# A change to a kernel

A Trainium2 kernel in raw Bass. Each change is traced through the code before it is run; then its result is given, and at the end why.

## The inputs

From the reference program:

~~~python
D_MODEL = 1024
BATCH = 1
SEQ = 2048
DEPTH = 2
CHUNK = 64
HEAD_DIM = 64
RMS_EPS = 1e-6
ATTN_SCALE = HEAD_DIM ** -0.5
A_HEADS = 4
A_V_DIM = 2 * HEAD_DIM
A_QK = A_HEADS * 2 * HEAD_DIM
A_WIDTH = A_HEADS * A_V_DIM
A_Q_BLOCK = 128
B_HEADS = 8
B_KV_HEADS = 2
B_GROUP = B_HEADS // B_KV_HEADS
B_WIDTH = B_HEADS * HEAD_DIM
B_KV = B_KV_HEADS * HEAD_DIM
WINDOW = 128
WINDOW_CHUNKS = WINDOW // CHUNK
T5_BUCKETS = 32
T5_MAX_DIST = 128
C_HEADS = 16
C_WIDTH = C_HEADS * HEAD_DIM
C_LEFT_CHUNKS = 8
C_BAND = (C_LEFT_CHUNKS + 1) * CHUNK
C_REL_CLIP = 128
EVEN_SIZES = (A_QK, A_QK, A_WIDTH, A_WIDTH, B_WIDTH, B_KV, B_KV, B_WIDTH)
EVEN_IN = 2 * A_QK + 2 * A_WIDTH + 2 * B_WIDTH + 2 * B_KV
EVEN_OUT = A_WIDTH + B_WIDTH
ODD_IN = 4 * C_WIDTH
N_EVEN = (DEPTH + 1) // 2
N_ODD = DEPTH // 2
kernel_name = 'chunk_causal_hybrid_diffattn_swa_chunkattn'
_drawn_inputs = setup_inputs
def setup_inputs(seed: int = 0) -> dict:
    key = jax.random.key(seed)
    ks = jax.random.split(key, 12)
    def nrm(k, shape, scale):
        return jax.random.normal(k, shape, jnp.float32) * scale
    return {
        'x': nrm(ks[0], (BATCH, SEQ, D_MODEL), 1.0),
        'norm_g': 1.0 + nrm(ks[1], (DEPTH, D_MODEL), 0.02),
        'final_g': 1.0 + nrm(ks[2], (D_MODEL,), 0.02),
        't5_table': nrm(ks[3], (T5_BUCKETS, A_HEADS + B_HEADS), 0.2),
        'w_in_even': nrm(ks[4], (N_EVEN, D_MODEL, EVEN_IN), D_MODEL ** -0.5),
        'w_out_even': nrm(ks[5], (N_EVEN, EVEN_OUT, D_MODEL), EVEN_OUT ** -0.5),
        'lam_params': nrm(ks[6], (N_EVEN, 4, HEAD_DIM), 0.1),
        'subln_g': 1.0 + nrm(ks[7], (N_EVEN, A_V_DIM), 0.02),
        'sinks': nrm(ks[8], (N_EVEN, B_HEADS), 0.5),
        'w_in_odd': nrm(ks[9], (N_ODD, D_MODEL, ODD_IN), D_MODEL ** -0.5),
        'w_out_odd': nrm(ks[10], (N_ODD, C_WIDTH, D_MODEL), C_WIDTH ** -0.5),
        'c_rel_bias': nrm(ks[11], (N_ODD, C_HEADS, 2 * C_REL_CLIP + 1), 0.2),
    }
def setup_inputs(seed=0):
    import zlib
    import numpy as np
    out = dict(_drawn_inputs(seed))
    spreads = {}
    factors = {'norm_g': 4.019, 'final_g': 7.758, 'subln_g': 8.0, 'sinks': 64.0, 'c_rel_bias': 7.612}
    for name, (base, spread) in spreads.items():
        noise = np.random.default_rng([zlib.crc32(name.encode()), seed]).standard_normal(out[name].shape)
        drawn = base * np.exp(spread * noise) if base else spread * noise
        out[name] = jnp.asarray(drawn.astype(out[name].dtype))
    for name, factor in factors.items():
        out[name] = (out[name] * factor).astype(out[name].dtype)
    return out
~~~

## The kernel

This version passes the check below. Parts that the changes do not touch are left out, as marked.

~~~python
from contextlib import ExitStack
import concourse.bass as bass
from concourse import mybir
F32 = mybir.dt.float32
F32R = mybir.dt.float32r
ALU = mybir.AluOpType
ACT = mybir.ActivationFunctionType
AX = mybir.AxisListType
P = 128
SEQ, D = 2048, 1024
KC = D // P
TILES = SEQ // P
BLK = 512
NBLK = SEQ // BLK
TPB = BLK // P
# ... lines 16 to 18 left out
A_HEADS, B_HEADS, B_GROUP, C_HEADS = 4, 8, 4, 16
# ... lines 20 to 24 left out
NEAR = 2 * P
REL = 383
ROW = 384
SLAB = 256
# ... lines 29 to 46 left out
def sharpen(nc, link, inv, mean, work):
    link(nc.vector.tensor_tensor(work, inv, inv, ALU.mult))
    link(nc.vector.tensor_tensor(work, work, mean, ALU.mult))
    link(nc.vector.tensor_scalar(work, work, -0.5, 1.5, ALU.mult, ALU.add))
    link(nc.vector.tensor_tensor(inv, inv, work, ALU.mult))
class Stage:
    def __init__(self, nc, ctx, name, before=None):
        self.nc, self.ctx, self.name, self.before = nc, ctx, name, before
        self.semaphores = []
    def clear_before(self, eng):
        for sem in self.before.semaphores if self.before else []:
            eng.sem_clear(sem)
    def sb(self, name, shape, dt=F32):
        return self.ctx.enter_context(self.nc.sbuf_tensor(f"{self.name}_{name}", shape, dt))
    def ps(self, name, shape):
        return self.ctx.enter_context(self.nc.psum_tensor(f"{self.name}_{name}", shape, F32))
    def sem(self, name):
        self.semaphores.append(self.ctx.enter_context(self.nc.semaphore(f"{self.name}_{name}")))
        return self.semaphores[-1]
    def sems(self, name, n):
        return [self.sem(f"{name}{i}") for i in range(n)]
def project(nc, before, name, keep, x_dram, g_dram, w_dram, w_loaded, blocks, slabs, scr, held, ahead, src=None, ready=None):
    with ExitStack() as ctx:
        st = Stage(nc, ctx, name, before)
        norm = g_dram is not None
# ... lines 72 to 77 stand in the diff
        a_hi, a_lo = places[0:7], places[7:14]
        w_hi = st.sb("w_hi", [P, 7, HK, P], F32R)
        w_lo = st.sb("w_lo", [P, 7, HK, P], F32R)
        raws = [st.sb("w_raw0", [P, KC * SLAB]) if ready is None else ready.w, st.sb("w_raw1", [P, KC * SLAB])]
# ... lines 82 to 84 left out
        hi_out = st.sb("hi_out", [P, 2, HT], F32R)
        lo_out = st.sb("lo_out", [P, 2, HT], F32R)
        full_out = st.sb("full_out", [P, 2, HT])
        first_sum, near_sum, far_sum = (st.sb(x, [P, HT]) for x in ("first_sum", "near_sum", "far_sum"))
        XS = 4
        x_sb = st.sb("x", [P, XS if ready is None else 2, D])
        x_buf = [x_sb[:, i, :] for i in range(XS)] if ready is None else [ready.x[:, 0, :], ready.x[:, 1, :], x_sb[:, 0, :], x_sb[:, 1, :]]
        g_sb = st.sb("g", [P, D])
# ... lines 93 to 95 left out
        acc_ps = st.ps("acc", [P, 6, HT])
        acc = [acc_ps[:, i, :] for i in range(6)]
        g_loaded = st.sem("g_loaded")
        x_loaded = st.sems("x_loaded", XS) if ready is None else ready.x_loaded
        sq_done, mean_done, root_done, inv_done, xn_done, xn_stored = (
            st.sem(x) for x in ("sq_done", "mean_done", "root_done", "inv_done", "xn_done", "xn_stored"))
        x_turned, cast, split, dve_sums, pool_sums = (st.sem(x) for x in ("x_turned", "cast", "split", "dve_sums", "pool_sums"))
        lent_loaded, laid_loaded = st.sem("lent_loaded"), st.sem("laid_loaded")
        half_loaded = {o: st.sem(f"half_loaded{o}") for o in ("a11", "a12", "a21", "a22")}
        w_cast, w_made, w_lent = st.sem("w_cast"), st.sem("w_made"), st.sem("w_lent")
        mm_done, copied, taken, act_done, dve_done, v_turned = (
            st.sem(x) for x in ("mm_done", "copied", "taken", "act_done", "dve_done", "v_turned"))
        stored_a, stored_b = st.sems("stored_a", 2), st.sems("stored_b", 2)
        if norm:
# ... lines 110 to 119 left out
            tables_loaded, rows_stored, rows_spread = st.sem("tables_loaded"), st.sem("rows_stored"), st.sem("rows_spread")
            ident_set, rows_set, chain, dots_set, exps_set = (st.sem(x) for x in ("ident_set", "rows_set", "chain", "dots_set", "exps_set"))
        qh, ql, gt = scr["qh"], scr["ql"], scr["gt"]
# ... lines 123 to 125 left out
        N = len(slabs)
        G = PASSES * N
# ... lines 128 to 134 left out
        LENT, LAID = (4, 5), (6, 7)
# ... lines 136 to 157 left out
        def halves_of(q):
            b = 2 * q if q < 3 * PAIRS // 2 else 2 * (q - 2)
            second, first = tile_at(b), tile_at(b + 1)
# ... lines 161 to 197 left out
        def block_of(n):
# ... lines 199 to 201 left out
            return blocks[2 * slabs[s] + cols], p * 2 * HT + rows * HT
        kinds = [block_of(n)[0][0] for n in range(4 * G)]
        seconds = [sum(k != "v" for k in kinds[:n]) for n in range(4 * G + 1)]
        vs = [n for n in range(4 * G) if kinds[n] == "v"]
        v_index = {n: i for i, n in enumerate(vs)}
        V = len(vs) // PASSES
# ... lines 208 to 213 stand in the diff
            return 6 * (n // 4) + TAKEN[n % 4]
        def quarters(e):
            r = raw[e % 2]
# ... lines 217 to 220 left out
        block = ctx.enter_context(nc.Block())
        @block.gpsimd
        def _(pool):
            st.clear_before(pool)
            def load_weights(e):
                first = slabs[e % N] * SLAB
                pool.dma_start(raw[e % 2], w_v[:, :, first:first + SLAB]).then_inc(w_loaded[e % 2], 16)
# ... lines 228 to 321 left out
            for sem in stored_a + stored_b:
                pool.wait_ge(sem, 16 * 2 * N)
            for free, load in ahead.loads():
                pool.wait_ge(mm_done, 7 * (G - 1) + free)
                load(pool)
        @block.sync
        def _(sp):
            def load_tile(b):
# ... lines 330 to 333 left out
                sem = lent_loaded if b in LENT else laid_loaded if b in LAID else x_loaded[slot_of(b)]
                sp.dma_start(tile_at(b), (x_v if b < 2 * PAIRS else xn_v)[tile_of(b)]).then_inc(sem, 16)
# ... lines 336 to 365 left out
            def store_rows():
                sp.wait_ge(rows_set, 3)
                for r, row in enumerate((row_a, row_b, row_c)):
                    sp.dma_start(scr[("row_a", "row_b", "row_c")[r]], row).then_inc(rows_stored, 16)
            def spread_row(r):
                sp.wait_ge(rows_stored, 48)
                one = scr[("row_a", "row_b", "row_c")[r]][0:1, 0:1]
                heads = (A_HEADS, B_HEADS, C_HEADS)[r]
                rows = bass.AP(tensor=one.tensor, offset=one.offset, ap=[[REL, heads], [0, P], [1, REL]])
                sp.dma_start(scr[("skew_a", "skew_b", "skew_c")[r]][:, :, 0:REL], rows).then_inc(rows_spread, 16)
            def store(n):
                (kind, factor, dest, at), first = block_of(n)
                buf, halves = n % 2, (stored_a[n % 2], stored_b[n % 2])
                if kind == "qk":
                    sp.wait_ge(act_done, n + 1)
                    sp.dma_start(qh[at:at + P, first:first + HT], hi_out[:, buf, :].bitcast(F32)).then_inc(stored_a[buf], 16)
                    sp.wait_ge(dve_done, seconds[n + 1])
# ... lines 383 to 391 stand in the diff
                    for part, sem in enumerate(halves):
                        if dest == "v0_a":
                            token = first + part * 2 * P
                            sp.dma_start(scr[dest][token:token + 2 * P, at:at + P].rearrange("(t p) c -> p t c", p=P),
                                         values[:, 2 * part:2 * part + 2, :]).then_inc(sem, 16)
                        else:
                            sp.dma_start(scr[dest][at // HD + part][:, first // P:first // P + TPB, :],
                                         values[:, :, part * HD:(part + 1) * HD]).then_inc(sem, 16)
# ... lines 400 to 404 left out
            for e in range(G):
# ... lines 406 to 418 left out
                    store(n)
                if norm and p == 1 and s == 0:
                    load_tables()
                if norm and p == 1 and s == 6:
# ... lines 423 to 430 stand in the diff
        def _(act):
            def square(b, t, junk):
                arrived(act, b)
                place = x_buf[b[1] % XS] if isinstance(b, tuple) else tile_at(b)
# ... lines 435 to 455 left out
            def cast_weights(e, k):
                if e >= G:
# ... lines 458 to 463 left out
                nc.scalar.activation(w_hi[:, k, :, :], w_source(e, k), ACT.Copy).then_inc(w_cast, 1)
            def leave(n):
                (kind, factor, dest, at), first = block_of(n)
                buf = n % 2
# ... lines 468 to 474 stand in the diff
                    act.wait_ge(v_turned, v_index[n] + 1)
                    nc.scalar.activation(hi_out[:, buf, :].bitcast(F32), turned[v_index[n] % 2][:, :, :].rearrange("p t c -> p (t c)"), ACT.Copy).then_inc(act_done, 1)
                    return
                act.wait_ge(taken, taken_at(n))
                if kind == "qk":
                    nc.scalar.activation(hi_out[:, buf, :], full_out[:, buf, :], ACT.Copy, scale=factor).then_inc(act_done, 1)
                else:
                    nc.scalar.activation(lo_out[:, buf, :].bitcast(F32), full_out[:, buf, :], ACT.Sigmoid).then_inc(act_done, 1)
# ... lines 483 to 587 left out
        def _(dve):
# ... lines 589 to 685 left out
            def fill_row(row, tab, heads, part):
                runs = t5_runs()
                cut = (len(runs) + 1) // 2
                for start, length, b in (runs[:cut], runs[cut:])[part]:
                    last = nc.vector.tensor_copy(row[:, start:start + length], tab[:, b:b + 1].to_broadcast([heads, length]))
                chained(last)
            def fill_first():
                dve.wait_ge(tables_loaded, 96)
                chained(nc.vector.tensor_tensor(prod, lam_sb[:, 0:4:2, :], lam_sb[:, 1:4:2, :], ALU.mult))
                nc.vector.reduce_sum(dots, prod, AX.X).then_inc(dots_set, 1)
            def fill_last():
# ... lines 697 to 699 left out
                nc.vector.tensor_scalar(row_a, row_a, tab_a[:, far:far + 1], -1.0, ALU.subtract, ALU.mult).then_inc(rows_set, 1)
                nc.vector.tensor_scalar(row_b, row_b, -1.0, None, ALU.mult).then_inc(rows_set, 1)
                nc.vector.tensor_scalar(row_c, row_c, tab_c[:, 0:1], -1.0, ALU.subtract, ALU.mult).then_inc(rows_set, 1)
                chained(nc.vector.tensor_scalar(keep["sink"][:, :], keep["sink"][:, :], -1.0, None, ALU.mult))
                nc.vector.tensor_scalar(keep["sub_g"][:, :], sub_g, 1.0 - LAM_INIT, None, ALU.mult)
# ... lines 705 to 707 left out
            def room(n):
                if n < 2:
                    return
                if kinds[n - 2] == "v":
                    dve.wait_ge(v_turned, v_index[n - 2] + 1)
                else:
                    dve.wait_ge(dve_done, seconds[n - 1])
            def second(n):
                (kind, factor, dest, at), first = block_of(n)
                buf = n % 2
                if kind == "v":
                    return
                dve.wait_ge(act_done, n + 1)
                if kind == "qk":
# ... lines 722 to 728 stand in the diff
            if norm:
                for q in range(PAIRS):
                    mean_pair(q)
                    invert_pair(q)
# ... lines 733 to 748 left out
            nc.vector.tensor_copy(full_out[:, 0, :], x[:, :]).then_inc(taken, 1)
# ... lines 750 to 754 left out
            nc.vector.tensor_tensor(full_out[:, 1, :], z[:, :], far_sum[:, :], ALU.add).then_inc(taken, 1)
# ... lines 756 to 761 left out
            nc.vector.tensor_tensor(full_out[:, 0, :], w[:, :], far_sum[:, :], ALU.add).then_inc(taken, 1)
# ... lines 763 to 767 left out
            nc.vector.tensor_tensor(full_out[:, 1, :], z[:, :], near_sum[:, :], ALU.add).then_inc(taken, 1)
            second(3)
            for e in range(1, G):
# ... lines 771 to 799 left out
                nc.vector.tensor_copy(full_out[:, n % 2, :], x[:, :]).then_inc(taken, 1)
# ... lines 801 to 813 left out
                nc.vector.tensor_tensor(full_out[:, (n + 1) % 2, :], z[:, :], far_sum[:, :], ALU.add).then_inc(taken, 1)
# ... lines 815 to 854 left out
        def _(pe):
            def turn(q, o):
# ... lines 857 to 859 left out
                bank, source = bank_of(q, o), operand_of(q, o)
# ... lines 861 to 952 left out
            for e in range(1, G):
                product(e, 0)
                if e >= 1 and kinds[4 * e - 1] == "v":
# ... lines 956 to 962 left out
                if kinds[4 * e] == "v":
# ... lines 964 to 968 left out
                if kinds[4 * e + 1] == "v":
# ... lines 970 to 972 left out
                    turn_early(S4)
                if kinds[4 * e + 2] == "v":
                    turn_values(4 * e + 2)
        return st
# ... lines 977 to 985 stand in the diff
        eng.dma_start(self.low[rows, slots, cols].bitcast(F32), source).then_inc(self.loaded, 16)
    def keys(self, eng):
        for part, rows in (("qh", slice(0, HD)), ("ql", slice(HD, P))):
            self.load(eng, part, A_W, rows, slice(0, 2))
    def queries(self, eng):
        for part, near, far in (("qh", slice(0, HD), slice(HD, P)), ("ql", slice(HD, P), slice(0, HD))):
            self.load(eng, part, 0, near, slice(2, 6, 2))
            self.load(eng, part, 0, far, slice(3, 6, 2))
    def loads(self):
        return [(2, self.keys), (6, self.queries)]
# ... lines 996 to 1004 stand in the diff
                eng.dma_start(self.whole[:, slot, 0:self.COLS].bitcast(F32), self.scr[part][row:row + P, 0:self.COLS]).then_inc(self.loaded, 16)
    def loads(self):
        return [(4, self.both)]
def skewed(rows, first, heads):
    one = rows[first:first + 1, 0:1, P - 1:P]
    return bass.AP(tensor=one.tensor, offset=one.offset, ap=[[ROW - 1, P], [P * ROW, heads], [1, NEAR]])
def diff_attn(nc, before, keep, scr, ssq, share, after, ahead):
    with ExitStack() as ctx:
        st = Stage(nc, ctx, "a", before)
# ... lines 1014 to 1019 left out
        PART = 2 * BLK
        bias_z = st.sb("bias", [P, NEAR + A_HEADS * PART])
        zeros = bias_z[:, 0:PART]
        bias = bias_z[:, NEAR:NEAR + A_HEADS * PART].rearrange("p (h j) -> p h j", h=A_HEADS)
# ... lines 1024 to 1027 left out
        out_t = st.sb("out_t", [P, 2, BLK])
# ... lines 1029 to 1040 left out
        bias_loaded, mask_set, chain = (st.sem(x) for x in ("bias_loaded", "mask_set", "chain"))
        qk_done, moved, exp_done, diff_done, turned_done, prob_t_done, pv_done, out_done, sq_done = (
            st.sem(x) for x in ("qk_done", "moved", "exp_done", "diff_done", "turned_done", "prob_t_done", "pv_done", "out_done", "sq_done"))
        out_turned, out_left = (st.sem(x) for x in ("out_turned", "out_left"))
        stored = st.sems("stored", 2)
        LOADS = 13
        steps = [(h, i) for h in range(A_HEADS) for i in range(TILES)]
        G = len(steps)
        parts = {}
        part = 0
# ... lines 1051 to 1068 left out
        block = ctx.enter_context(nc.Block())
        def load_map(eng, h, m, n):
            cols = slice(n * BLK, (n + 1) * BLK)
            b, loaded = h % 2, head_loaded[h % 2][n]
            q_at = (2 * h + m) * HD
            k_at = A_W + q_at
            for part_, at, other in ((scr["qh"], 0, HD), (scr["ql"], HD, 0)):
                eng.dma_start(k_sb[b][m][at:at + HD, cols].bitcast(F32), part_[k_at:k_at + HD, cols]).then_inc(loaded, 16)
                eng.dma_start(q_sb[b][m][0][at:at + HD, cols].bitcast(F32), part_[q_at:q_at + HD, cols]).then_inc(loaded, 16)
                eng.dma_start(q_sb[b][m][1][other:other + HD, cols].bitcast(F32), part_[q_at:q_at + HD, cols]).then_inc(loaded, 16)
        @block.sync
        def _(sp):
            def load(h):
                b = h % 2
                for n in range(NBLK):
                    cols = slice(n * BLK, (n + 1) * BLK)
# ... lines 1085 to 1092 left out
            for n in range(G // TPB):
                h, r = divmod(n, NBLK)
                sp.wait_ge(out_left, n + 1)
                sp.dma_start(scr["ot"][h * P:(h + 1) * P, r * BLK:(r + 1) * BLK], out_t[:, n % 2, :]).then_inc(stored[n % 2], 16)
                if r == NBLK - 1 and h + 2 < A_HEADS:
                    sp.wait_ge(pv_done, TILES * (h + 1))
# ... lines 1099 to 1104 stand in the diff
        @block.gpsimd
        def _(pool):
            nc.gpsimd.memset(bias[:, 0, PART - TPB * P:PART - NEAR], 0.0).then_inc(mask_set, 1)
            pool.wait_ge(bias_loaded, 16)
            nc.gpsimd.memset(bias[0:HD, 0, PART - HD:PART], MASKED).then_inc(mask_set, 1)
            nc.gpsimd.memset(bias_z[:, 0:NEAR], 0.0).then_inc(mask_set, 1)
            nc.gpsimd.memset(bias[:, 0, 0:PART - TPB * P], 0.0).then_inc(mask_set, 1)
            nc.gpsimd.memset(bias[:, 1:A_HEADS, 0:PART - NEAR], 0.0).then_inc(mask_set, 1)
            pool.wait_ge(bias_loaded, 32)
            nc.gpsimd.memset(bias[0:HD, 1:A_HEADS, PART - HD:PART], MASKED).then_inc(mask_set, 1)
# ... lines 1115 to 1120 stand in the diff
            def qk(g, m, x):
                h, i = steps[g]
                if x >= len(parts[g, m]):
                    return
                if g == 0 and m == 0 and x == 0:
                    pe.wait_ge(ahead.loaded, ahead.LOADED)
                elif m == 0 and x == 0 and i % TPB == 0:
                    pe.wait_ge(head_loaded[h % 2][i // TPB], 16 * LOADS * (h // 2 + 1) - (ahead.SPARED if h % 2 == 0 and i == 0 else 0))
# ... lines 1129 to 1131 left out
                for first in range(0, tiles, TPB):
                    some = min(TPB, tiles - first)
                    for s in range(2):
                        q = q_sb[h % 2][m][s][:, i * P:(i + 1) * P]
                        last = nc.tensor.matmul(logits[n % RING][:, first * P:(first + some) * P], q,
                                                k_sb[h % 2][m][:, (at + first) * P:(at + first + some) * P], start=s == 0, stop=s == 1)
                last.then_inc(qk_done, 1)
            left = [0, 0]
            def by_halves(source, t, cols):
                for r in range(2):
                    rows = slice(r * HD, (r + 1) * HD)
                    last = nc.tensor.transpose(turned[:, r, t * HD:(t + 1) * HD], source[rows, cols], keep["ident"][rows, rows])
# ... lines 1144 to 1195 left out
        def _(dve):
# ... lines 1197 to 1218 left out
            def difference(g):
# ... lines 1220 to 1224 left out
                for n, at, tiles in diffs[g]:
                    cols = slice(at * P, (at + tiles) * P)
                    nc.vector.scalar_tensor_tensor(out=prob[0][g % 3][:, cols], in0=prob[1][g % 2][:, cols], scalar=ratio[:, 0:1],
                                                   in1=prob[0][g % 3][:, cols], op0=ALU.mult, op1=ALU.add).then_inc(diff_done, 1)
            def output(g):
# ... lines 1230 to 1233 left out
                nc.vector.tensor_scalar(out[:, g % SLOTS, :], o_ps[g % 2][:, :], inv_sum[:, g % 8, 0:1], None, ALU.mult).then_inc(out_done, 1)
# ... lines 1235 to 1248 left out
        def _(act):
            def exponentials(g, m):
# ... lines 1251 to 1254 left out
                nc.scalar.activation(p, p, ACT.Exp, bias=neg_max[:, j:j + 1], scale=-1.0, accum_out=row_sum[:, g % 2, m:m + 1]).then_inc(exp_done, 1)
# ... lines 1256 to 1263 left out
            def out_leaves(n):
                act.wait_ge(out_turned, n + 1)
                if n >= 2:
                    act.wait_ge(stored[n % 2], 16 * (n // 2))
# ... lines 1268 to 1275 left out
            act.dma_start(bias[:, 0:1, PART - NEAR:PART], skewed(scr["skew_a"], 0, 1)).then_inc(bias_loaded, 16)
            act.dma_start(v_sb[0][:, 0:TPB, :], scr["v0_a"][0:BLK, 0:P].rearrange("(t p) c -> p t c", p=P)).then_inc(head_loaded[0][0], 16)
            for g in range(G + 5):
                if 2 <= g < G + 2:
                    leave(g - 2, 0)
                if g < G:
                    exponentials(g, 0)
                if g == 0:
                    act.wait_ge(bias_loaded, 16)
                    act.dma_start(bias[:, 1:A_HEADS, PART - NEAR:PART], skewed(scr["skew_a"], 1, A_HEADS - 1)).then_inc(bias_loaded, 16)
                if 2 <= g < G + 2:
# ... lines 1287 to 1289 left out
                if g < G:
                    exponentials(g, 1)
                if 4 <= g < G + 4:
                    squares(g - 4)
        return st
# ... lines 1295 to 1303 stand in the diff
    def load_keys(self, sp, b, loaded):
        for x, part in enumerate((self.scr["qh"], self.scr["ql"])):
            for at in (0, HD):
                row = 3 * A_W + b * HD
                sp.dma_start(self.share[4 * b + 2 + x][at:at + HD, :].bitcast(F32), part[row:row + HD, :]).then_inc(loaded, 16)
    def load(self, sp):
        self.load_keys(sp, 0, self.loaded)
        for b in range(2):
            for x, part in enumerate((self.scr["qh"], self.scr["ql"])):
                row = 2 * A_W + b * P
                sp.dma_start(self.share[4 * b + x].bitcast(F32), part[row:row + P, :]).then_inc(self.loaded, 16)
        sp.dma_start(self.v_sb, self.scr["v0_b"].rearrange("h p t d -> p h t d")).then_inc(self.loaded, 16)
    def load_more(self, sp):
        self.load_keys(sp, 1, self.keys_loaded)
    def fill_bias(self, pool):
        nc, bias, masked = self.nc, self.bias, self.masked
        pool.dma_start(bias[:, :, 0:NEAR], skewed(self.scr["skew_b"], 0, B_HEADS)).then_inc(self.bias_loaded, 16)
        pool.wait_ge(self.bias_loaded, 16)
        nc.gpsimd.memset(bias[0:HD, :, NEAR - HD:NEAR], MASKED).then_inc(masked, 1)
        pool.wait_ge(masked, 1)
        nc.gpsimd.memset(bias[0:HD, :, 0:HD], MASKED).then_inc(masked, 1)
        pool.wait_ge(masked, 2)
        nc.gpsimd.memset(bias[HD:P, :, 0:P], MASKED).then_inc(masked, 1)
        pool.wait_ge(masked, 3)
class SecondReady:
    def __init__(self, nc, ctx, w_dram, w_loaded):
        self.x = ctx.enter_context(nc.sbuf_tensor("ready_x", [P, 2, D], F32, side="right"))
        self.w = ctx.enter_context(nc.sbuf_tensor("ready_w", [P, KC * SLAB], F32, side="right"))
        self.x_loaded = [ctx.enter_context(nc.semaphore(f"ready_x{i}")) for i in range(4)]
        self.w_v, self.w_loaded = w_dram.rearrange("(c p) n -> p c n", p=P), w_loaded
    def load_tiles(self, sp, tiles):
        for b, t in enumerate((TPB, 0)):
# ... lines 1336 to 1338 left out
class OutputReady:
    def __init__(self, nc, ctx, name, scr, heads, blocks):
        def sb(what, shape):
            return ctx.enter_context(nc.sbuf_tensor(f"{name}_{what}", shape, F32, side="right"))
        self.nc, self.heads, self.earlier = nc, heads, KC - heads // 2
        self.o, self.g = ([blocks[2 * b + x].bitcast(F32).rearrange("p a (c t) -> p (a c) t", t=BLK) for b in range(2)] for x in (0, 1))
        self.wide = sb("wide", [P, 2, KC, P])
        self.sums, self.inv_sums = sb("sums", [P, heads, TILES]), sb("inv_sums", [P, heads, TILES])
        self.inverted, self.widened = (ctx.enter_context(nc.semaphore(f"{name}_{x}")) for x in ("inverted", "widened"))
        self.tile_loaded = [ctx.enter_context(nc.semaphore(f"{name}_tile_loaded{i}")) for i in range(TPB)]
        self.stored = [ctx.enter_context(nc.semaphore(f"{name}_stored{i}")) for i in range(TILES // TPB)]
        self.ot, self.gt = (scr[x].rearrange("(c p) t -> p c t", p=P) for x in ("ot", "gt"))
    def load(self, sp):
        for i in range(TPB):
            for buf, part in ((self.o[0], self.ot), (self.g[0], self.gt)):
                sp.dma_start(buf[:, :, i * P:(i + 1) * P], part[:, :, i * P:(i + 1) * P]).then_inc(self.tile_loaded[i], 16)
    def widen(self, t, rms):
# ... lines 1356 to 1358 left out
        nc.gpsimd.tensor_copy(self.wide[:, t % 2, n:KC, :].rearrange("p c (h d) -> p (c h) d", d=HD),
                              self.inv_sums[:, :, t:t + 1].to_broadcast([P, self.heads, HD])).then_inc(self.widened, 1)
def band_attn(nc, before, name, keep, scr, heads, back, q_row, k_row, v_dram, skew, o_row, w_dram, w_loaded, w_hi, w_lo, post, share, ahead):
    with ExitStack() as ctx:
# ... lines 1363 to 1368 stand in the diff
        MAIN = 4
# ... lines 1370 to 1376 stand in the diff
        turned = st.ps("turned", [P, 2, BLK])
        turned_far = st.ps("turned_far", [P, BLK])
        o_ps = st.ps("o", [P, BLK])
        HALVES = 2
        HALF = SEQ // HALVES
        pair_loaded = [st.sems(f"pair_loaded{b}_", HALVES) for b in range(2)]
        FIRST = ((0, NEAR), (NEAR, 3 * NEAR), (3 * NEAR, SEQ))
# ... lines 1384 to 1386 left out
        bias_masked, bias_set = (st.sem(x) for x in ("bias_masked", "bias_set"))
        qk_done, max_done, exp_done, pv_done, o_done = (
            st.sem(x) for x in ("qk_done", "max_done", "exp_done", "pv_done", "o_done"))
        pair_turned, far_begun, main_copied, far_copied = (st.sem(x) for x in ("pair_turned", "far_begun", "main_copied", "far_copied"))
        stored = post.stored
        W_PART = P
        w_raw = st.sb("w_raw", [P, KC, W_PART])
        w_hi_done, w_lo_done = (st.sem(x) for x in ("w_hi_done", "w_lo_done"))
        w_v = w_dram.rearrange("(c p) n -> p c n", p=P)
        HP = heads // 2
# ... lines 1397 to 1419 left out
        def load_qk(eng, hp, n):
            b, cols, loaded = hp % 2, slice(n * HALF, (n + 1) * HALF), pair_loaded[hp % 2][n]
            for x, part in enumerate((scr["qh"], scr["ql"])):
                eng.dma_start(q_sb[b][x][:, cols].bitcast(F32), part[q_row + hp * P:q_row + (hp + 1) * P, cols]).then_inc(loaded, 16)
                eng.dma_start(k_sb[b][x][:, cols].bitcast(F32), part[k_row + hp * P:k_row + (hp + 1) * P, cols]).then_inc(loaded, 16)
# ... lines 1425 to 1428 left out
        def _(sp):
# ... lines 1430 to 1434 left out
            def store(hp, r):
# ... lines 1436 to 1438 left out
                sp.dma_start(scr["ot"][rows, r * BLK:(r + 1) * BLK], o_out[:, n % 2, :]).then_inc(stored[r], 16)
            for hp in range(HP):
                for r in range(STORES):
# ... lines 1442 to 1445 left out
                            load_qk(sp, hp + 1, n)
                        sp.wait_ge(pv_done, TILES * hp)
                        for n in range(HALVES):
                            load_v(sp, hp + 1, n)
# ... lines 1450 to 1455 stand in the diff
            masks = [0]
            def mask(ins):
                masks[0] += 1
                ins.then_inc(bias_masked, 1)
                pool.wait_ge(bias_masked, masks[0])
            def load_bias(hp):
# ... lines 1462 to 1464 left out
                pool.dma_start(bias[:, two, WIDE - NEAR:WIDE], skewed(skew, 2 * hp, 2)).then_inc(bias_loaded[hp % 2], 16)
            def finish_bias(hp):
                pool.wait_ge(bias_loaded[hp % 2], 16 * (hp // 2 + 1))
                two = slice(2 * (hp % 2), 2 * (hp % 2) + 2)
                nc.gpsimd.memset(bias[0:HD, two, WIDE - HD:WIDE], MASKED).then_inc(bias_set, 1)
                pool.wait_ge(bias_set, hp + 1)
            load_bias(0)
            mask(nc.gpsimd.memset(bias[:, 0:2, 0:WIDE - NEAR], 0.0))
            mask(nc.gpsimd.memset(bias[HD:P, 0:2, 0:HD], MASKED))
            finish_bias(0)
            load_bias(1)
            mask(nc.gpsimd.memset(bias[:, 2:4, 0:WIDE - NEAR], 0.0))
            mask(nc.gpsimd.memset(bias[HD:P, 2:4, 0:HD], MASKED))
# ... lines 1478 to 1494 left out
            pool.wait_ge(w_lo_done, D // W_PART)
            pool.wait_ge(post.inverted, 1)
# ... lines 1497 to 1499 left out
        def _(pe):
            def qk(s):
                hp, i = divmod(s, TILES)
                b, w = hp % 2, width(s)
                if hp == 0:
                    if i == 0:
                        pe.wait_ge(ahead.loaded, ahead.LOADED)
# ... lines 1507 to 1572 left out
        def _(dve):
            def maximum(s, half):
# ... lines 1575 to 1582 left out
                nc.vector.tensor_tensor_reduce(out=prob[:, j, 0:n], in0=logits[half][:, END - n:END], in1=bias[:, b, WIDE - n:WIDE],
# ... lines 1584 to 1598 left out
            nc.vector.reciprocal(post.inv_sums[:, :, :], sums[:, :, :]).then_inc(post.inverted, 1)
        @block.scalar
        def _(act):
            def exponential(s, half):
                hp, i = divmod(s, TILES)
                j = (2 * s + half) % 4
                act.wait_ge(max_done, 2 * s + half + 1)
                p = prob[:, j, 0:width(s) * P]
                nc.scalar.activation(p, p, ACT.Exp, bias=neg_max[:, j:j + 1], scale=-1.0,
# ... lines 1608 to 1613 stand in the diff
            def far_leaves(s):
                act.wait_ge(pair_turned, s + 1)
                if s >= 2:
                    act.wait_ge(pv_done, s - 1)
# ... lines 1618 to 1630 left out
def small_attn(nc, before, keep, scr, w_dram, w_loaded, w_hi, w_lo, post, share, ready, ssq, rms):
    with ExitStack() as ctx:
        st = Stage(nc, ctx, "b", before)
        q_sb = [[share[4 * b + x] for x in range(2)] for b in range(2)]
        k_sb = [[share[4 * b + 2 + x] for x in range(2)] for b in range(2)]
        v_sb, bias, sums = ready.v_sb, ready.bias, post.sums
        TWO = 2
        prob = st.sb("prob", [P, 2, TWO, 2, NEAR])
        prob_t = st.sb("prob_t", [P, 2, 4 * TWO, P])
        o_out = st.sb("o_out", [P, TILES // TPB, BLK])
        neg_max = st.sb("neg_max", [P, B_HEADS, TILES])
        sink_exp = st.sb("sink_exp", [P, B_HEADS, TILES])
# ... lines 1643 to 1649 left out
        HALF = SEQ // HALVES
        pair_loaded = [st.sems(f"pair_loaded{b}_", HALVES) for b in range(2)]
        qk_done, max_done, exp_done, turned_done, copied, pv_done, o_done = (
            st.sem(x) for x in ("qk_done", "max_done", "exp_done", "turned_done", "copied", "pv_done", "o_done"))
        sink_less, sink_done, summed = (st.sem(x) for x in ("sink_less", "sink_done", "summed"))
        mean_done, root_done, rms_done = (st.sem(x) for x in ("mean_done", "root_done", "rms_done"))
        w_hi_done, w_lo_done = (st.sem(x) for x in ("w_hi_done", "w_lo_done"))
        stored = post.stored
# ... lines 1658 to 1660 left out
        N = HP * PER
# ... lines 1662 to 1679 left out
        def _(sp):
            ready.load_more(sp)
            for hp in range(HP):
                for r in range(STORES):
# ... lines 1684 to 1686 left out
                    sp.dma_start(scr["ot"][rows, r * BLK:(r + 1) * BLK], o_out[:, r, :]).then_inc(stored[r], 16)
# ... lines 1688 to 1691 left out
                    if r == 0 and hp == HP - 1:
                        sp.wait_ge(stored[0], 16 * HP)
# ... lines 1694 to 1696 left out
        def _(pool):
# ... lines 1698 to 1709 left out
            pool.wait_ge(w_lo_done, D // W_PART)
# ... lines 1711 to 1768 left out
        def _(dve):
# ... lines 1770 to 1774 left out
            nc.vector.tensor_scalar(mean[:, :, :], ssq[:, :, :], 1.0 / P, EPS, ALU.mult, ALU.add).then_inc(mean_done, 1)
# ... lines 1776 to 1786 left out
            def leaves(n):
# ... lines 1788 to 1790 left out
                for lo, hi in copies_of(n):
                    nc.vector.tensor_copy(prob_t[:, n % 2, lo:hi, :].rearrange("p x (r q) -> p r x q", r=2),
                                          turned[:, :, lo * HD:hi * HD].rearrange("p r (x q) -> p r x q", q=HD)).then_inc(copied, 1)
            for n in range(N + 1):
                if n < N:
                    maxima(n)
                if n == N:
                    dve.wait_ge(max_done, 2 * TWO * N)
                    nc.vector.tensor_tensor(sink_exp[:, :, :], neg_max[:, :, :], keep["sink"][:, :].unsqueeze(2).to_broadcast([P, B_HEADS, TILES]), ALU.subtract).then_inc(sink_less, 1)
# ... lines 1800 to 1808 left out
            nc.vector.reciprocal(post.inv_sums[:, :, :], sums[:, :, :]).then_inc(post.inverted, 1)
        @block.scalar
        def _(act):
            def exponentials(n):
                hp = n // PER
                for j, i in tiles_of(n):
                    for half in range(2):
# ... lines 1816 to 1818 left out
                        nc.scalar.activation(p, p, ACT.Exp, bias=neg_max[:, h, i:i + 1], scale=-1.0, accum_out=sums[:, h, i:i + 1]).then_inc(exp_done, 1)
            def output_leaves(g):
                act.wait_ge(pv_done, 2 * (g + 1))
                hp, r = divmod(g, STORES)
                if hp >= 1:
                    act.wait_ge(stored[r], 16 * hp)
                nc.scalar.activation(o_out[:, r, :], o_ps[:, g % 2, :], ACT.Copy).then_inc(o_done, 1)
# ... lines 1826 to 1833 left out
                if n >= 2 and n % 2 == 1:
                    output_leaves(n // 2 - 1)
        return st
def output(nc, before, name, keep, scr, x_dram, w_hi, w_lo, y_dram, norm_dram, gain_dram, post, rms=None, after=None):
    with ExitStack() as ctx:
        st = Stage(nc, ctx, name, before)
        o_sb, g_sb = post.o, post.g
        m_hi = st.sb("m_hi", [P, 2, KC, P], F32R)
        m_lo = st.sb("m_lo", [P, 2, KC, P], F32R)
        gated, mix = st.sb("gated", [P, KC, P]), st.sb("mix", [P, KC, P])
        x_sb = st.sb("x", [P, 2, D])
        y_sb = st.sb("y", [P, 2, D])
        n_sb = st.sb("n", [P, 2, D])
        gain = st.sb("gain", [P, D])
        ssq, mean, root, inv = (st.sb(x, [P, TILES]) for x in ("ssq", "mean", "root", "inv"))
        acc = [st.ps(f"acc{i}", [P, BLK]) for i in range(4)]
        junk = st.ps("junk", [P, D])
        spread = st.ps("spread", [P, 2, KC * HD])
        spread_tokens = spread[:, :, :].rearrange("p r (c t) -> p c r t", t=HD)
        spread_done, scaled = (st.sem(x) for x in ("spread_done", "scaled"))
        gain_loaded = st.sem("gain_loaded")
        blk_loaded, x_loaded, y_stored, n_stored = (st.sems(x, 2) for x in ("blk_loaded", "x_loaded", "y_stored", "n_stored"))
        mixed, hi_done, lo_done, mm_done, y_done = (st.sem(x) for x in ("mixed", "hi_done", "lo_done", "mm_done", "y_done"))
        sq_done, mean_done, root_done, inv_done, normed = (st.sem(x) for x in ("sq_done", "mean_done", "root_done", "inv_done", "normed"))
        ot = scr["ot"].rearrange("(c p) t -> p c t", p=P)
        gt = scr["gt"].rearrange("(c p) t -> p c t", p=P)
        x_v, y_v, n_v = (None if d is None else d.rearrange("(t p) d -> t p d", p=P) for d in (x_dram, y_dram, norm_dram))
        block = ctx.enter_context(nc.Block())
        @block.gpsimd
        def _(pool):
# ... lines 1864 to 1866 left out
            for t in range(2, TILES):
                pool.wait_ge(spread_done, t - 1)
                post.widen(t, rms)
        @block.sync
        def _(sp):
            def load_block(b):
# ... lines 1873 to 1875 left out
                sp.wait_ge(post.stored[b], 16 * (post.heads // 2))
                for buf, part in ((o_sb, ot), (g_sb, gt)):
                    sp.dma_start(buf[b % 2][:, :, :], part[:, :, b * BLK:(b + 1) * BLK]).then_inc(blk_loaded[b % 2], 16)
# ... lines 1879 to 1885 left out
            for t in range(TILES):
# ... lines 1887 to 1892 left out
                if y_v is not None:
                    sp.wait_ge(y_done, 2 * (t + 1))
                    sp.dma_start(y_v[t], y_sb[:, t % 2, :]).then_inc(y_stored[t % 2], 16)
# ... lines 1896 to 1903 left out
        def _(act):
# ... lines 1905 to 1910 left out
            for t in range(TILES):
# ... lines 1912 to 1916 left out
                nc.scalar.activation(junk[:, :], y_sb[:, t % 2, :], ACT.Square, accum_out=ssq[:, t:t + 1]).then_inc(sq_done, 1)
# ... lines 1918 to 1920 left out
        def _(dve):
# ... lines 1922 to 1926 left out
            def split(t):
                b = t // TPB
                if b == 0:
                    dve.wait_ge(post.tile_loaded[t], 32)
                elif t % TPB == 0:
# ... lines 1932 to 1934 left out
                nc.vector.tensor_tensor(gated[:, :, :].rearrange("p c (r t) -> p c r t", t=HD), g_sb[b % 2][:, :, tokens].rearrange("p c (r t) -> p c r t", t=HD),
                                        spread_tokens, ALU.mult).then_inc(scaled, 1)
                dve.wait_ge(scaled, t + 1)
                nc.vector.tensor_tensor(mix[:, :, :], o_sb[b % 2][:, :, tokens], gated[:, :, :], ALU.mult).then_inc(mixed, 1)
                dve.wait_ge(hi_done, t + 1)
                nc.vector.tensor_tensor(m_lo[:, t % 2, :, :], mix[:, :, :], m_hi[:, t % 2, :, :].bitcast(F32), ALU.subtract).then_inc(lo_done, 1)
            split(0)
            dve.wait_ge(gain_loaded, 16)
            for t in range(TILES):
                if t + 1 < TILES:
                    split(t + 1)
                dve.wait_ge(x_loaded[t % 2], 16 * (t // 2 + 1))
                if t >= 2:
                    if y_v is not None:
                        dve.wait_ge(y_stored[t % 2], 16 * (t // 2))
                    dve.wait_ge(n_stored[t % 2], 16 * (t // 2))
                for half in range(2):
                    u = 2 * t + half
                    dve.wait_ge(mm_done, u + 1)
                    cols = slice(half * BLK, (half + 1) * BLK)
                    nc.vector.tensor_tensor(y_sb[:, t % 2, cols], acc[u % 4][:, :], x_sb[:, t % 2, cols], ALU.add).then_inc(y_done, 1)
                dve.wait_ge(sq_done, t + 1)
                nc.vector.tensor_scalar(mean[:, t:t + 1], ssq[:, t:t + 1], 1.0 / D, EPS, ALU.mult, ALU.add).then_inc(mean_done, 1)
# ... lines 1958 to 1960 left out
                nc.vector.scalar_tensor_tensor(out=n_sb[:, t % 2, :], in0=y_sb[:, t % 2, :], scalar=inv[:, t:t + 1],
                                               in1=gain[:, :], op0=ALU.mult, op1=ALU.mult).then_inc(normed, 1)
        @block.tensor
        def _(pe):
            def spreads(t):
                if t >= 1:
                    pe.wait_ge(scaled, t)
                pe.wait_ge(post.widened, (t + 1) * (2 if post.earlier else 1))
                for c in range(KC):
                    for r in range(2):
                        rows = slice(r * HD, (r + 1) * HD)
                        last = nc.tensor.transpose(spread[:, r, c * HD:(c + 1) * HD], post.wide[rows, t % 2, c, :], keep["ident"][rows, rows])
# ... lines 1973 to 1996 left out
def trunk(nc, src, out):
    scr = {name: nc.dram_tensor(f"scr_{name}", shape, dt, kind="Internal").ap() for name, shape, dt in (
# ... lines 1999 to 2002 left out
    with ExitStack() as ctx:
        keep = {name: ctx.enter_context(nc.sbuf_tensor(f"keep_{name}", shape, F32)) for name, shape in (
            ("ident", [P, P]), ("sink", [P, B_HEADS]), ("sub_g", [P, 1]), ("nlam", [P, 1]))}
        w_loaded = [ctx.enter_context(nc.semaphore(f"w_loaded{i}")) for i in range(6)]
        x, norm_g = src["x"][0], src["norm_g"]
        def out_weights(where, name):
            return [where.enter_context(nc.sbuf_tensor(f"{name}_{part}", [P, KC, D], F32R, side="right")) for part in ("hi", "lo")]
# ... lines 2010 to 2016 left out
        with ExitStack() as later:
            with ExitStack() as both:
                low = both.enter_context(nc.sbuf_tensor("share0_low", [P, 6, SEQ], F32R))
                first_ahead = FirstAhead(nc, ctx, scr, low)
# ... lines 2021 to 2023 left out
                with ExitStack() as near:
# ... lines 2025 to 2029 left out
                    high = mid.enter_context(nc.sbuf_tensor("share0_high", [P, 2, SEQ], F32R, side="right"))
                    share += [high[:, x, :] for x in range(2)]
                    post = OutputReady(nc, mid, "post0", scr, B_HEADS, [low[:, 2 * x:2 * x + 2, :] for x in range(3)] + [high[:, :, :]])
# ... lines 2033 to 2035 left out
            whole = ctx.enter_context(nc.sbuf_tensor("share1", [P, 8, SEQ], F32R))
            band_ahead = BandAhead(nc, ctx, scr, whole)
            stage = project(nc, stage, "p1", keep, scr["xn"], None, src["w_in_odd"][0], (w_loaded[2], w_loaded[5]), odd,
                            tuple(range(16)), scr, [whole[:, x, :] for x in range(8)], band_ahead, ready=second)
        with ExitStack() as mid:
            w_hi, w_lo = out_weights(mid, "w_out1")
            post = OutputReady(nc, mid, "post1", scr, C_HEADS, [whole[:, 2 * x:2 * x + 2, :] for x in range(4)])
# ... lines 2043 to 2058 left out
~~~

## The check

Each version is built for the chip and then run in the instruction-level simulator with its race detector on. The run must end, and the outputs must be finite and agree with the reference within bounds. A version can fail by a data race, a semaphore race, a deadlock, NaN or inf, wrong values, a read of memory that it has not written, or a refusal by the build. The simulator fills memory that was never written with NaN and refuses most reads of bytes that still belong to an earlier tile. The race detector takes semaphore waits and drains, with what follows from them, as order. Queue order serves between TensorE's matmuls and transposes, except in the row-tile case below; on another engine it does not order a compute instruction's write after an earlier compute instruction's read, whatever the distance. It also counts as data races, when nothing orders them, two engines on one PSUM bank and 32-partition quadrant, reads included; two matmuls from different row tiles of one tiling mode into one bank and quadrant; and two Pool instructions in which different Q7 cores both read or both write the same 16 partitions, the cores being counted from each operand's start partition. A wait on an engine's compute instruction covers its earlier compute instructions. Most reads of SBUF or PSUM bytes last written under another tensor's name are refused, padding included.

## Change 1, to the kernel above

~~~diff
--- before.py
+++ after.py
@@ -72,6 +72,7 @@
         HK, HT = KC // 2, BLK
         PASSES = SEQ // (2 * HT)
         A11, S2, S1, A12, S3, A22, S4 = range(7)
+        last_out = st.sb("last_out", [P, HT])
         own = 14 - len(held)
         own_sb = st.sb("operands", [P, own, HK * HT], F32R)
         places = [place.rearrange("p (c t) -> p c t", c=HK) for place in held + [own_sb[:, i, :] for i in range(own)]]
@@ -208,6 +209,10 @@
         TAKEN = (2, 4, 5, 6)
         MADE = (1, 4, 5, 6, 8, 10, 11)
         MADE_SUMS = (0, 2, 1, 0, 3, 4, 0)
+        def after_gate(n):
+            return kinds[n] == "gate" and kinds[n - 2] == "gate"
+        def to_last(n):
+            return n == 4 * G - 1
         def made_before(e):
             return 11 * e if e <= 1 else 11 * e - 7
         def taken_at(n):
@@ -383,9 +388,10 @@
                     sp.dma_start(ql[at:at + P, first:first + HT], lo_out[:, buf, :].bitcast(F32)).then_inc(stored_b[buf], 16)
                 elif kind == "gate":
                     sp.wait_ge(dve_done, seconds[n + 1])
-                    for part, sem in enumerate(halves):
+                    source = last_out[:, :] if to_last(n) else hi_out[:, buf, :].bitcast(F32)
+                    for part, sem in enumerate((ahead.gates_stored, ahead.gates_stored) if to_last(n) else halves):
                         lo = part * HT // 2
-                        sp.dma_start(gt[at:at + P, first + lo:first + lo + HT // 2], hi_out[:, buf, lo:lo + HT // 2].bitcast(F32)).then_inc(sem, 16)
+                        sp.dma_start(gt[at:at + P, first + lo:first + lo + HT // 2], source[:, lo:lo + HT // 2]).then_inc(sem, 16)
                 else:
                     sp.wait_ge(act_done, n + 1)
                     values = hi_out[:, buf, :].bitcast(F32).rearrange("p (t c) -> p t c", c=P)
@@ -423,8 +429,8 @@
                     store_rows()
                 if norm and p == 1 and 7 <= s <= 9:
                     spread_row(s - 7)
-            for sem in stored_a + stored_b:
-                sp.wait_ge(sem, 16 * 2 * G)
+            for n, sem in enumerate(stored_a + stored_b):
+                sp.wait_ge(sem, 16 * (2 * G - n % 2))
             if norm:
                 sp.wait_ge(rows_spread, 48)
         @block.scalar
@@ -468,7 +474,9 @@
                 if n < 2:
                     act.wait_ge(pool_sums, SUMS)
                     act.wait_ge(x_turned, turn_at(PAIRS - 1, A22) + 1)
-                if n >= 2:
+                if n >= 2 and after_gate(n):
+                    act.wait_ge(dve_done, seconds[n - 1])
+                elif n >= 2:
                     act.wait_ge(stored_a[buf], 16 * (n // 2))
                     act.wait_ge(stored_b[buf], 16 * (n // 2))
                 if kind == "v":
@@ -722,7 +730,11 @@
                     nc.vector.scalar_tensor_tensor(out=lo_out[:, buf, :], in0=full_out[:, buf, :], scalar=factor, in1=hi_out[:, buf, :].bitcast(F32),
                                                    op0=ALU.mult, op1=ALU.subtract).then_inc(dve_done, 1)
                 else:
-                    nc.vector.tensor_tensor(hi_out[:, buf, :].bitcast(F32), full_out[:, buf, :], lo_out[:, buf, :].bitcast(F32), ALU.mult).then_inc(dve_done, 1)
+                    if n >= 2 and after_gate(n) and not to_last(n):
+                        dve.wait_ge(stored_a[buf], 16 * (n // 2))
+                        dve.wait_ge(stored_b[buf], 16 * (n // 2))
+                    gates = last_out[:, :] if to_last(n) else hi_out[:, buf, :].bitcast(F32)
+                    nc.vector.tensor_tensor(gates, full_out[:, buf, :], lo_out[:, buf, :].bitcast(F32), ALU.mult).then_inc(dve_done, 1)
             def low_head(o):
                 for q in range(PAIRS):
                     low(q, o)
@@ -977,9 +989,10 @@
 class FirstAhead:
     LOADED = 16 * 6
     SPARED = 16 * 12
+    GATES = 16 * 2
     def __init__(self, nc, ctx, scr, low):
         self.scr, self.low = scr, low
-        self.loaded = ctx.enter_context(nc.semaphore("first_ahead"))
+        self.loaded, self.gates_stored = (ctx.enter_context(nc.semaphore(x)) for x in ("first_ahead", "first_gates_stored"))
     def load(self, eng, part, row, rows, slots):
         cols = slice(0, BLK)
         source = self.scr[part][row:row + 2 * HD, cols].rearrange("(m p) t -> p m t", p=HD)
@@ -996,9 +1009,10 @@
 class BandAhead:
     COLS = 3 * NEAR
     LOADED = 16 * 4
+    GATES = 16 * 2
     def __init__(self, nc, ctx, scr, whole):
         self.scr, self.whole = scr, whole
-        self.loaded = ctx.enter_context(nc.semaphore("band_ahead"))
+        self.loaded, self.gates_stored = (ctx.enter_context(nc.semaphore(x)) for x in ("band_ahead", "band_gates_stored"))
     def both(self, eng):
         for x, part in enumerate(("qh", "ql")):
             for slot, row in ((x, 0), (2 + x, C_W)):
@@ -1099,6 +1113,7 @@
                     load(h + 2)
                 if r == NBLK - 1 and h + 2 == A_HEADS:
                     sp.wait_ge(pv_done, TILES * (h + 1))
+                    sp.wait_ge(ahead.gates_stored, ahead.GATES)
                     after.load(sp)
             for b in range(2):
                 sp.wait_ge(stored[b], 16 * (G // TPB // 2))
@@ -1115,6 +1130,7 @@
             pool.wait_ge(mask_set, 6)
             st.clear_before(pool)
             pool.wait_ge(pv_done, TILES)
+            pool.wait_ge(ahead.gates_stored, ahead.GATES)
             after.fill_bias(pool)
         @block.tensor
         def _(pe):
@@ -1295,9 +1311,9 @@
 class SmallReady:
     def __init__(self, nc, ctx, keep, scr, share):
         self.nc, self.keep, self.scr, self.share = nc, keep, scr, share
+        self.bias = ctx.enter_context(nc.sbuf_tensor("ready_bias", [P, B_HEADS, NEAR], F32))
         self.v_flat = ctx.enter_context(nc.sbuf_tensor("ready_v", [P, SEQ], F32))
         self.v_sb = self.v_flat[:, :].rearrange("p (h t d) -> p h t d", h=2, d=HD)
-        self.bias = ctx.enter_context(nc.sbuf_tensor("ready_bias", [P, B_HEADS, NEAR], F32))
         self.loaded, self.keys_loaded, self.bias_loaded, self.masked = (
             ctx.enter_context(nc.semaphore(f"ready_{x}")) for x in ("loaded", "keys_loaded", "bias_loaded", "masked"))
         self.LOADED, self.KEYS_LOADED = 16 * 9, 16 * 4
@@ -1363,6 +1379,7 @@
         st = Stage(nc, ctx, name, before)
         q_sb = [[share[4 * b + x] for x in range(2)] for b in range(2)]
         k_sb = [[share[4 * b + 2 + x] for x in range(2)] for b in range(2)]
+        o_out = st.sb("o_out", [P, 2, BLK])
         v_sb = st.sb("v", [P, 2, 2, TILES, HD])
         sums = post.sums
         WIDE = (back + 1) * P
@@ -1370,7 +1387,6 @@
         bias = st.sb("bias", [P, 4, WIDE])
         prob = st.sb("prob", [P, 4, WIDE])
         prob_t = st.sb("prob_t", [P, 2, back + 1, 2, P])
-        o_out = st.sb("o_out", [P, 2, BLK])
         neg_max = st.sb("neg_max", [P, 4])
         logits = [st.ps(f"logits{i}", [P, 2 * BLK]) for i in range(2)]
         END = BLK + NEAR
@@ -1450,6 +1466,7 @@
                     if r == 0 and hp == HP - 1:
                         sp.wait_ge(stored[0], 16 * HP)
                         sp.wait_ge(qk_done, TILES * hp)
+                        sp.wait_ge(ahead.gates_stored, ahead.GATES)
                         post.load(sp)
         @block.gpsimd
         def _(pool):
@@ -1608,6 +1625,8 @@
                                      accum_out=sums[:, 2 * hp + half, i:i + 1]).then_inc(exp_done, 1)
             def output_leaves(n):
                 act.wait_ge(pv_done, (n + 1) * GROUP)
+                if n == 0:
+                    act.wait_ge(ahead.gates_stored, ahead.GATES)
                 if n >= 2:
                     act.wait_ge(stored[(n - 2) % STORES], 16 * ((n - 2) // STORES + 1))
                 nc.scalar.activation(o_out[:, n % 2, :], o_ps[:, :], ACT.Copy).then_inc(o_done, 1)
~~~

### Trace

1. Hunks in order.
- project: new SBUF tile `last_out` [P, 512] F32, allocated first in the stage, 2 KiB per partition.
- Helpers `after_gate(n)` and `to_last(n)` (n = 4G−1).
- `store`, gate branch: the last block is stored from `last_out` and counts on `ahead.gates_stored`.
- SP's final waits: `16 * (2G − n % 2)`.
- ACT `leave`: after a gate block, waits on `dve_done` in place of `stored_a/b`.
- DVE `second`: takes over the `stored_a/b` waits; the last block writes `last_out`.
- FirstAhead and BandAhead: `GATES` = 32, semaphore `gates_stored`.
- diff_attn: SP and Pool wait on `gates_stored` before `after.load` and `after.fill_bias`.
- SmallReady: `ready_bias` allocated before `ready_v`.
- band_attn: `o_out` allocated first; SP waits before `post.load`, ACT waits in `output_leaves(0)`.

2. Kind of the last block. For p1, N = 16, PASSES = 2048/1024 = 2, G = 32, the last n is 127, buf 1, slab 15. The diff stores from `last_out` only in the gate branch. `blocks` and the p0 slab order are left out, so the printed lines do not give the kind. If block 4G−1 were not a gate, `gates_stored` would get no increment and the new waits would hang. EVEN_SIZES ends on a B_WIDTH part and the odd input has four C_WIDTH parts, which fits a gate in last place. The trace goes on for that case.

3. SP's final counts. `stored_a + stored_b` = [a0, a1, b0, b1], indices 0 to 3. Each block adds 16 to a[buf] and 16 to b[buf]. Each buf has 2G blocks. Block 127 (buf 1) now sends both DMAs to `gates_stored`. For G = 32, a0 and b0 reach 16·64 = 1024, and a1 and b1 reach 16·63 = 1008. The waits are `16*(64 − n%2)`: 1024, 1008, 1024, 1008. Each equals its total. Pool's wait `16 * 2 * N` = 512 is the end of pass 0 and is untouched by block 127.

4. ACT `leave(n)` for a gate after a gate. It writes `lo_out[:, buf]` with the Sigmoid. Who read `lo_out[buf]` for block n−2? The gate store reads only `hi_out`; the DVE multiply reads `lo_out`. `seconds[n-1]` counts non-v blocks in `kinds[:n-1]`, which includes n−2, so `act.wait_ge(dve_done, seconds[n - 1])` covers that read. `room(n)` uses the same index for block n−2, which agrees. Is an older DMA read of `lo_out[buf]` still open, for example `ql` of a qk block n−4? Then n−2 has `after_gate` false, and ACT itself waited `stored_b[buf] >= 16*((n-2)//2)` in `leave(n-2)`, which covers store n−4. Along a chain of gates the first gate of each buf carries that wait.

5. Negative index. For n = 0, 1, `kinds[n-2]` wraps round, but both calls are guarded by `n >= 2 and`. No wrap is evaluated.

6. DVE `second(n)` writes `hi_out[:, buf]`, which store n−2 reads. With `after_gate` true and n not last, DVE waits `stored_a/b[buf] >= 16*(n//2)`. For n = 126: 16·63 = 1008, blocks 0, 2, …, 124 of buf 0, so 63 stores. With `after_gate` false, ACT waited on the same values, and `dve.wait_ge(act_done, n + 1)` carries the order on. ACT's own earlier write of `hi_out` (qk block n−4) precedes its `act_done` increments, so that wait covers it too.

7. Can those waits be met by different increments? `stored_a[0] >= 1008` is awaited before `second(126)` increments `dve_done`, and store 126 waits `dve_done >= seconds[127]`. No later DMA on a0 is issued before the wait passes. For n = 127 no one waits on a1 at 16·63 before the write, and none is needed: `last_out` is written once. Store 127 goes to another semaphore, so a1 ends at 1008 from store 125. `gates_stored` gets two DMAs and every waiter asks for 32, the full total. The Trainium skill, "DMA: Bandwidth & Descriptors", warns that an intermediate count on a shared semaphore proves nothing; none is used here.

8. Deadlock? `second(n)` waits on store n−2, which waits on `second(n−2)` only. SP issues stores in order of n. ACT's wait on `second(n−2)` is for DVE work that needs `act_done >= n−1`, already given, and in a chain of gates also store n−4, which is earlier still. No cycle follows from the printed lines.

9. A non-gate block after a gate, such as the first blocks of pass 1 (n = 64, 65 in p1): `after_gate` is false, ACT waits 16·32 = 512 on a/b[buf], which implies `second(n−2)` finished and the store landed. `to_last` holds only for 127, so block 63 still counts on a1 and b1.

10. `last_out` operands. DVE `tensor_tensor` writes F32 in SBUF with inputs starting at partition 0. SP waits `dve_done >= seconds[128]` before reading `source[:, 0:256]` and `source[:, 256:512]`. The written range [P, 512] equals the read range.

11. The store of `last_out` now outlives the stage. Who reuses its bytes? In p1, `whole` precedes it on the left side, and `last_out` is the first stage tile, at offset 0 to 2 KiB after it. In band_attn `w_out1` and `wide` use `side="right"` (via `out_weights` and `sb`). The first stage tile is now `o_out` [P, 2, 512], 4 KiB, whose buf 0 lies on `last_out`. Its writer is ACT `output_leaves`, and n = 0 waits `gates_stored >= 32`. `v_sb` starts 4 KiB on, clear of it. The order of allocation matches the move in the diff.

12. In p0, `low` precedes `last_out`. The first left tile after it is taken to be `ready_bias` (8 KiB), now first in SmallReady; lines 2025 to 2029, where SmallReady is built, are left out. Its writer is `fill_bias` on Pool, behind the new wait. `ready_v`, 8 KiB on, is clear of `last_out`. If SmallReady is the first left allocation, both are safe.

13. DRAM `gt`. Block 127 writes `gt`; readers are `post.load` and `load_block`, both on SP. In band_attn SP waits on `gates_stored` before `post.load`, and `load_block` comes later on SP. For layer 0, SP waits in diff_attn at h = 2, before small_attn's `post.load`. p1's later writes to `gt` come after those reads.

14. Semaphore clears. `clear_before` clears only stage semaphores. a/b have all landed at SP's final waits. `gates_stored` belongs to the ahead objects, made on the trunk's `ctx`, and is not in `semaphores`. SP's wait on `dve_done` for store 127 has passed within its block. Two semaphores are added; the total cannot be formed from the printed lines. Space grows by 2 KiB in project, with no sum available.

15. Weighing. Counts agree (steps 3, 6, 7), each moved wait still orders its write, and no fault is certain on the printed lines. The riskiest new access is the reuse of `last_out`'s bytes while its store is in flight, closed by `act.wait_ge(ahead.gates_stored, ahead.GATES)` in band_attn and by the Pool wait in diff_attn. Open points are the left-out p0 allocation order, the last block's kind and the 2 KiB of space. The forecast is a pass.

Verdict before the run: it passes the check (chance of passing: 72 in 100).

### Result

The version failed with a data race.

~~~text
RaceCondition: Single-core race (core 0)
WRITE(o1_m_hi) without proper synchronization with prior op READ(c_o_out) that updates post1_stored2 to 128, but this WRITE only waited on post1_stored2 >= 112 since its last clear or decrement (7 increments before that are not counted). The prior op is SDMA packets on HWDGE queue of SP (qSPDynamicHW) engines 0,1,2,3,4,5,6,7,8,9,10,11,12,13,14,15 (#957 on engine 0).
Prior Instruction I-23662 :  SP DMACopy wait:S[c_o_done]>=31 out=[dt.float32@scr_ot_set+1836032:[[2048, 128], [1, 512]]] in=[dt.float32@c_o_out_set:[[1024, 128], [1, 512]]] queue=qSPDynamicHW mode=Copy oob_is_err=True cce_op=AluOpType.bypass single_packet=False ant_dge_precooked=True  update:S[post1_stored2]+=16
Current Instruction I-31673 : ACT Activation wait:S[o1_mixed]>=1 out=[dt.float32r@o1_m_hi_set:[[2048, 128], [1, 1024]]] in=[dt.float32@o1_mix_set:[[1024, 128], [1, 1024]], 0, 1, 0] func=ActivationFunctionType.Copy  update:S[o1_hi_done]++1
~~~

## Trying a fix

The write is ACT's first copy into `m_hi`. The read is SP's store of `c_o_out` behind `c_o_done` >= 31: n = 30, buffer 0, hp = 7, r = 2, the eighth store on `stored[2]`, which takes it to 128. The 112 is all that the write has behind it, from `output_leaves(30)`. Moving `o_out` to the head of band_attn set this off: `m_hi` heads the next stage, and its first 4 KiB fall on both `o_out` buffers. Step 11 asked who writes those bytes before, never after. Printed waits on `stored` in the output stage come only per block, in `load_block`. Store n = 31 on `stored[3]` is exposed likewise. A repair can put both final counts before `m_hi`; DVE ahead of `split(0)` suits, since ACT waits for `mixed`. Moving `o_out` back would put `v_sb` on `last_out`'s bytes.

~~~diff
--- before.py
+++ after.py
@@ -1958,4 +1958,6 @@
                 dve.wait_ge(hi_done, t + 1)
                 nc.vector.tensor_tensor(m_lo[:, t % 2, :, :], mix[:, :, :], m_hi[:, t % 2, :, :].bitcast(F32), ALU.subtract).then_inc(lo_done, 1)
+            for stored in post.stored[2:]:
+                dve.wait_ge(stored, 16 * (post.heads // 2))
             split(0)
             dve.wait_ge(gain_loaded, 16)
~~~

DVE now waits for 128 on `stored[2]` and `stored[3]`, the full totals for 16 heads, before the `mixed` increment that releases ACT, so both reads of `o_out` precede `m_hi`. In layer 0 the same lines ask for 64, four stores each, all issued by the stage before; no cycle arises. No space is added. The remaining risk is another overlap that the shift of band_attn's tiles brings and this race hid. Chance of passing: 84 in 100.

The patched version passed the check.

The patched version passed, not run on a chip; the waits cure the fault and keep the change. Holding all of `split(0)`, and layer 0 too, adds order: the first gating now waits for the late stores. A later place is after `scaled`, before `mix`. One correction: "from `output_leaves(30)`" is false. That call waits on `stored[0]`; the 112 is `output_leaves(28)`'s, 16 * (26 // 4 + 1). The message names only store 30 and buffer 0; that store 31 and buffer 1 are exposed too is read from the layout and rests on left-out lines of `output` and `trunk`.

## Why change 1 failed

The rule comes from the Trainium skill, "DMA: Bandwidth & Descriptors": only the full completion count shows that a DMA has finished. Before the change `o_out` lay behind `v_sb` (16 KiB), `bias`, `prob` and `prob_t`, beyond `m_hi`'s 8 KiB, so the late stores met no write of `m_hi`. On a chip nothing orders the pair either, so a late store could put `m_hi` data into `ot` (not run).

The trace in hindsight. No step visited `output`'s allocations or asked whether `band_attn` ends with its own stores landed.

Three printed places pointed to the fault: `stored = post.stored` with no wait in SP's printed lines for the stores that follow `post.load(sp)`; `load_block` waiting on `post.stored[b]` one stage later, which shows stores crossing the boundary; and `m_hi` as the first `st.sb` of `output`. Running `output_leaves` to n = 31 gives waits that cover stores up to n = 29 only.

Step 15's "no fault is certain on the printed lines" leans on the left-out end of ACT's block in `band_attn` and ACT's left-out waits in `output`. It did not list this reuse among its open points, and it named the wrong riskiest access. The counts of steps 3, 6, 7 and 9 (1024, 1008, 512, 32) hold.

To carry over. When a change puts a tile on other bytes and a DMA on that tile may outlive its stage, lay out the later tiles over its new bytes as well. Check that every compute write of those bytes is ordered after that DMA has finished, for example by a wait for its full count, the writer's own or another engine's.
